# A change to a kernel

A Trainium2 kernel in raw Bass. Each change is traced through the code before it is run; then its result is given, and at the end why.

## The inputs

From the reference program:

~~~python
D_MODEL = 1024
BATCH = 1
SEQ = 1024
DEPTH = 2
MEM_LEN = 256
A_HEADS = 8
A_HEAD_DIM = 64
IDX_HEADS = 4
IDX_DIM = 64
TOPK_MAX = 256
B_HEADS = 4
B_QK_DIM = 64
B_V_DIM = 2 * B_QK_DIM
MIX_WIDTH = A_HEADS * A_HEAD_DIM + B_HEADS * B_V_DIM
MEM_HEADS = 4
MEM_HEAD_DIM = D_MODEL // MEM_HEADS
D_FF = 2816
CONV_WIDTH = 3
ROPE_THETA = 500000.0
ROPE_FRACTION = 4
Q_BLOCK = 128
EPS = 1e-6
SPLITS = (A_HEADS * A_HEAD_DIM, A_HEAD_DIM, A_HEAD_DIM,
          IDX_HEADS * IDX_DIM, IDX_DIM, IDX_HEADS,
          2 * B_HEADS * B_QK_DIM, 2 * B_HEADS * B_QK_DIM, B_HEADS * B_V_DIM)
IN_WIDTH = sum(SPLITS)
kernel_name = 'hybrid_dsa_diffattn_convglu_trunk'
_drawn_inputs = setup_inputs
def setup_inputs(seed: int = 0) -> dict:
    key = jax.random.key(seed)
    ks = jax.random.split(key, 24)
    f32 = jnp.float32
    def nrm(k, shape, scale):
        return jax.random.normal(k, shape, f32) * scale
    def gain(k, shape):
        return 1.0 + 0.02 * jax.random.normal(k, shape, f32)
    offset = jax.random.randint(ks[2], (BATCH, 1), 0, 1024, dtype=jnp.int32)
    positions = offset + jnp.arange(SEQ, dtype=jnp.int32)[None, :]
    return {
        'x': nrm(ks[0], (BATCH, SEQ, D_MODEL), 1.0),
        'mem': nrm(ks[1], (BATCH, MEM_LEN, D_MODEL), 1.0),
        'positions': positions,
        'mix_norm_g': gain(ks[3], (DEPTH, D_MODEL)),
        'w_in': nrm(ks[4], (DEPTH, D_MODEL, IN_WIDTH), D_MODEL ** -0.5),
        'lambda_q1': nrm(ks[5], (DEPTH, B_QK_DIM), 0.1),
        'lambda_k1': nrm(ks[6], (DEPTH, B_QK_DIM), 0.1),
        'lambda_q2': nrm(ks[7], (DEPTH, B_QK_DIM), 0.1),
        'lambda_k2': nrm(ks[8], (DEPTH, B_QK_DIM), 0.1),
        'diff_norm_g': gain(ks[9], (DEPTH, B_V_DIM)),
        'w_out': nrm(ks[10], (DEPTH, MIX_WIDTH, D_MODEL), MIX_WIDTH ** -0.5),
        'mem_attn_norm_g': gain(ks[11], (DEPTH, D_MODEL)),
        'mem_norm_g': gain(ks[12], (DEPTH, D_MODEL)),
        'w_q_mem': nrm(ks[13], (DEPTH, D_MODEL, D_MODEL), D_MODEL ** -0.5),
        'w_kv_mem': nrm(ks[14], (DEPTH, D_MODEL, 2 * D_MODEL), D_MODEL ** -0.5),
        'w_o_mem': nrm(ks[15], (DEPTH, D_MODEL, D_MODEL), D_MODEL ** -0.5),
        'ffn_norm_g': gain(ks[16], (DEPTH, D_MODEL)),
        'w_gate_up': nrm(ks[17], (DEPTH, D_MODEL, 2 * D_FF), D_MODEL ** -0.5),
        'conv_w': nrm(ks[18], (DEPTH, CONV_WIDTH, D_FF), CONV_WIDTH ** -0.5),
        'conv_b': nrm(ks[19], (DEPTH, D_FF), 0.02),
        'w_down': nrm(ks[20], (DEPTH, D_FF, D_MODEL), D_FF ** -0.5),
        'final_norm_g': gain(ks[21], (D_MODEL,)),
    }
def setup_inputs(seed=0):
    import zlib
    import numpy as np
    out = dict(_drawn_inputs(seed))
    spreads = {}
    factors = {'diff_norm_g': 3.555,
     'mem_attn_norm_g': 8.0,
     'mem_norm_g': 8.0,
     'ffn_norm_g': 3.036,
     'conv_b': 4.238,
     'final_norm_g': 2.742}
    for name, (base, spread) in spreads.items():
        noise = np.random.default_rng([zlib.crc32(name.encode()), seed]).standard_normal(out[name].shape)
        drawn = base * np.exp(spread * noise) if base else spread * noise
        out[name] = __import__('jax').numpy.asarray(drawn.astype(out[name].dtype))
    for name, factor in factors.items():
        out[name] = (out[name] * factor).astype(out[name].dtype)
    return out
~~~

## The kernel

This version passes the check below. Parts that the changes do not touch are left out, as marked.

~~~python
from contextlib import ExitStack
import math
import numpy as np
import concourse.bass as bass
from concourse import mybir
DEPTH, T, D, MEM, F = 2, 1024, 1024, 256, 2816
P = 128
KC = D // P
NB = T // P
HALF = 512
A_HEADS, DH, I_HEADS, B_HEADS = 8, 64, 4, 4
TOPK = 256
EPS = 1e-6
NEG = -1.0e30
FG = [4, 8, 5, 5]
NF = F // P
SEL = [qb for qb in range(NB) if (qb + 1) * P > TOPK]
SO = [P * qb * (qb + 1) // 2 for qb in range(NB)]
SC_W = P * NB * (NB + 1) // 2
HALF_ROT, REST = 8, 48
W_RA, W_RB, W_IQ, W_VA, W_KA = 14 * HALF_ROT, 16 * HALF_ROT, 5 * REST, DH + I_HEADS + REST, DH + I_HEADS
R_RA1, R_RA2, R_IQ = 0, W_RA, 2 * W_RA
R_VA = R_IQ + W_IQ
R_KB = R_VA + W_VA
R_RB1 = R_KB + 8 * REST
R_RB2 = R_RB1 + W_RB
R_QB = R_RB2 + W_RB
R_QA = R_QB + 8 * REST
C_VB = R_QA + 8 * REST
IN_W = C_VB + B_HEADS * P
G_MIX, G_MQ, G_MK, G_FF, G_DIFF = 0, 8, 16, 24, 32
G_CB, G_CW, G_LAM = 33, 33 + NF, 33 + 4 * NF
G_W = G_LAM + 4 * DH
def weight_units():
    u = [("ra", i, KC, W_RA) for i in range(2)] + [("iq", 0, KC, P), ("iq", 1, KC, W_IQ - P), ("va", 0, KC, W_VA)]
    u += [("kb", i, KC, P) for i in range(3)] + [("rb", i, KC, W_RB) for i in range(2)] + [("qb", i, KC, P) for i in range(3)]
    u += [("vb", (p, h), KC // 2, 2 * P) for p in range(2) for h in range(2)]
    u += [("qa", i, KC, P) for i in range(3)]
    u += [("out", m, KC, P) for m in range(KC)]
    u += [("qm", m, KC, P) for m in range(KC)]
    u += [("om", m, KC, P) for m in range(KC)]
    u += [("gate", 0, KC, P), ("up", 0, KC, P)]
    for g, n in enumerate(FG):
        u += [("down", (g, m), n, P) for m in range(KC)]
    return u
UNITS = weight_units()
U = len(UNITS)
U_AT = {(k, i): n for n, (k, i, _, _) in enumerate(UNITS)}
F0 = [sum(FG[:g]) for g in range(len(FG))]
OM, DOWN = U_AT["om", 0], U_AT["down", (0, 0)]
PRODUCTS = [("B22", "a"), ("B11", "b"), ("X3", "a"), ("X4", "b"), ("X1", "c"), ("X6", "a"), ("X7", "b")]
NPR = len(PRODUCTS)
NQ = NPR * (NF - 1)
SUMS = [0, 1, 4, 5, 6]
BLOCKS_AT = {m: [("X6", m)] for m in range(4)}
BLOCKS_AT.update({m: [("X4", m - 4), ("X3", m - 4)] for m in range(4, 7)})
BLOCKS_THEN = [[("X4", 3), ("X3", 3)], [("X1", k) for k in range(4)], [("X7", k) for k in range(4)]]
BLOCKS = sum((BLOCKS_AT[m] for m in range(7)), []) + sum(BLOCKS_THEN, [])
NBL = len(BLOCKS)
N_EARLY = sum(len(BLOCKS_AT[m]) for m in range(7))
def blocks_until(b):
    i = BLOCKS.index(b)
    return i + 1 + KC * (i >= N_EARLY)
RAW_FIRST = [b for b in BLOCKS if b[0] in ("X1", "X3", "X4")]
SUM_FIRST = [b for b in BLOCKS if b[0][0] == "X"]
CHUNK_AT = [0, 1, 2, 3] + [8, 9, 10, 11, 4, 5, 6, 7] + [0, 1, 2, 3, 12] + [13, 8, 9, 10, 11]
SPLIT_AT = {(g - 1, m + KC - FG[g]): F0[g] + m for g in range(1, len(FG)) for m in range(FG[g])}
def parts(n):
    kind, _, kc, _ = UNITS[n]
    return [range(0, kc // 2), range(kc // 2, kc)] if kind == "out" else [range(kc)]
def splits(n, part=-1):
    return sum(len(parts(i % U)) for i in range(n)) + range(len(parts(n % U)))[part] + 1
N_PROJ = U_AT["qa", 2] + 1
FIRST_ROW = {"ra": R_RA1, "iq": R_IQ, "va": R_VA, "kb": R_KB, "rb": R_RB1, "qb": R_QB, "qa": R_QA}
TILES = [n for n in range(N_PROJ) if UNITS[n][0] != "vb"]
TILE_ROW = {}
for _n in TILES:
    TILE_ROW[_n] = FIRST_ROW[UNITS[_n][0]] + sum(UNITS[_m][3] for _m in TILES if _m < _n and UNITS[_m][0] == UNITS[_n][0])
FROM_PSUM = ("qb", "qa")
def section(n):
    return U_AT[UNITS[n][0], 1] + 1 if UNITS[n][0] in ("ra", "rb") else n + 1
def section_tiles(n):
    return TILES.index(n) + 1
TILES_OF = {m: [r for r, n in enumerate(TILES) if section(n) == m] for m in range(N_PROJ + 1)}
VW_AFTER = U_AT["kb", 0]
MEM_AFTER = U_AT["iq", 1]
I_BLOCKS = {U_AT["kb", 0]: [7, 6], U_AT["kb", 1]: [5, 4], U_AT["kb", 2]: [3, 2]}
I_LAST = U_AT["kb", 2]
ROUNDS = {n: 2 for n in range(I_LAST + 2, N_PROJ)}
ROUNDS[section(U_AT["rb", 0])] = 1
for _n in (U_AT["rb", 1], U_AT["vb", (0, 0)], U_AT["vb", (0, 1)], U_AT["vb", (1, 1)]):
    ROUNDS[_n] = 3
STEPS = [(h, NB - 1 - i if h % 2 else i) for h in range(B_HEADS) for i in range(NB)]
STEP_AT = {step: u for u, step in enumerate(STEPS)}
POOL_SPLITS = range(U_AT["qb", 0], N_PROJ + 1)
B_STEPS = [u for u, (_, qb) in enumerate(STEPS) if qb < NB // 2][:32 - sum(ROUNDS.values())]
B_LATE = 3
KV_JOBS = 4 * KC
KV_B = {12: [0], 13: [1], 14: [2], 15: [3], 16: [4], 17: [5], 18: [6], 19: [7], 28: [8], 29: [9], 30: [10], 31: [11]}
KV_A = {1: [12], 2: [13], 3: [14], 4: [15], 5: [16], 6: [17, 18], 7: [19, 20], 8: [21, 22], 9: [23, 24], 10: [25, 26], 11: [27, 28], 12: [29, 30], 13: [31]}
assert sorted(sum(KV_B.values(), []) + sum(KV_A.values(), [])) == list(range(KV_JOBS))
KV_SLOT = (N_PROJ + 1) % 2
assert U % 2 == 0
def b_events():
    ev = []
    steps = STEPS
    for u in range(len(steps) + 3):
        if u < len(steps):
            ev += [("S", *steps[u], 0), ("S", *steps[u], 1)]
        ev += [("KV", j) for j in KV_B.get(u, [])]
        if u >= 3:
            ev.append(("V", *steps[u - 3]))
        if 2 <= u < len(steps) + 2:
            ev.append(("T", *steps[u - 2]))
    return ev
def a_units():
    return [(qb, g) for qb in reversed(range(NB)) for g in range(2)]
def layer_jobs(l):
    j = []
    for n in range(N_PROJ):
        kind, i, _, _ = UNITS[n]
        if kind != "vb":
            j.append(("unit", n))
        elif i[1] == 0:
            j += [("VB", i[0], 0), ("VB", i[0], 1)]
        j += [("ssq", 0), ("ssqc", 0)] * (n == 0) + [("TVW",)] * (n == VW_AFTER)
        j += [("TM0", 0), ("TM0", 1)] * (l == 0 and n == MEM_AFTER)
        j += [("I", qb, h) for qb in I_BLOCKS.get(n, []) for h in range(I_HEADS)]
    j += b_events()[:-B_LATE] + a_events()
    j += [("unit", U_AT["out", m]) for m in range(KC)]
    for kind, i in MEMORY:
        if kind == "qm":
            j.append(("unit", U_AT["qm", i]))
        else:
            j += [("ssqc", 1)] if kind == "ssqc" else [(kind, i, 0), (kind, i, 1)]
    j += [("unit", U_AT["om", m]) for m in range(KC)]
    j += [("unit", U_AT["gate", 0]), ("ssq", 2), ("unit", U_AT["up", 0])]
    for f in range(1, NF):
        j += [("GU", f), ("GUc", f)]
    j += [("unit", n) for n in range(DOWN, len(UNITS))]
    return j
OUT_ORDER = [5, 6, 7, 4, 0, 1, 2, 3]
MEMORY = [("qm", 0), ("ssqc", 1), ("qm", 1), ("qm", 2), ("SM", 0), ("qm", 3), ("qm", 4), ("SM", 1), ("qm", 5), ("qm", 6), ("qm", 7)]
MEMORY += [("TM", 0), ("SM", 2), ("VM", 0), ("TM", 1), ("SM", 3), ("VM", 1), ("TM", 2), ("TM", 3), ("VM", 2), ("VM", 3)]
def a_events():
    un = a_units()
    ev = []
    for v in range(len(un) + 2):
        done = v // 2 - 1 if v % 2 and v >= 3 else None
        scores = [("SA", *un[v], i) for i in range(4)] if v < len(un) else []
        turned = a_transposes(*un[v - 1]) if 1 <= v <= len(un) else []
        ev += [("KV", j) for j in KV_A.get(v, [])]
        if v == 0:
            late = b_events()[-B_LATE:]
            ev += scores[:1] + late[:2] + scores[1:3] + late[2:]
        else:
            ev += scores[:3]
        if v == 2:
            ev += [("TB", h) for h in range(2, B_HEADS)]
        if done is not None:
            ev += [("VA", un[2 * done][0], g) for g in range(2)]
        ev += turned[:1] + scores[3:] + turned[1:]
        if v == 1:
            ev += [("TB", h) for h in range(2)]
    return ev
def a_transposes(qb, g):
    return [("TA", qb, g, k) for k in range(0, qb + 1, 2)]
JOBS = [(0, "X", tb) for tb in range(NB)] + [(l, *job) for l in range(DEPTH) for job in layer_jobs(l)]
JOBS += [(DEPTH - 1, "Y", 0), (DEPTH - 1, "ssqc", 3)] + [(DEPTH - 1, "Y", tb) for tb in range(1, NB)]
J = {name: n for n, name in enumerate(JOBS)}
assert len(J) == len(JOBS)
SETS = 4
N_POOL = 3
FIRST_SEL = (B_HEADS - 1) * NB + 4
assert FIRST_SEL > B_STEPS[-1] + 1
BY_VEC, BY_ACT = SEL[:3], SEL[3:]
TAB_STEPS = 12
REFUSED = 16384.0
NORMS = 3
def program(nc, x, mem, pos, cols, gfin, w_in, w_out, w_q, w_kv, w_o, w_gu, w_dn, ident_in, vecs_in, cmask_in, h_spill, qk_spill, v_spill, cs_spill, act_spill, xm_spill, kv_spill, out):
    f32, f32r, i32, i16, u16, u8, i8 = (mybir.dt.float32, mybir.dt.float32r, mybir.dt.int32, mybir.dt.int16, mybir.dt.uint16, mybir.dt.uint8, mybir.dt.int8)
    ALU, ACT, AX = mybir.AluOpType, mybir.ActivationFunctionType, mybir.AxisListType
    ctx = ExitStack()
    with ctx:
        base = (nc.sbuf_base + 63) // 64 * 64
        def at(name, shape, dt, off):
            return nc.alloc_sbuf_tensor_at(name, shape, dt, offset=base + off)
        KB = 1024
        XH, XL, RING, TAB, HB, AB = 0, 32 * KB, 64 * KB, 88 * KB, 96 * KB, 128 * KB
        AB_W = 18496
        CONST = AB + AB_W * 4
        xs_hi = at("xs_hi", [P, KC, T], f32r, XH)
        xs_lo = at("xs_lo", [P, KC, T], f32r, XL)
        pt_a = at("pt_a", [P, 2, NB, HALF], f32, XH)
        p_a = at("p_a", [P, 2, 4, T], f32, XL)
        tok_in = at("tok_in", [P, NB, D], f32, XH)
        y_fin = at("y_fin", [P, KC, T], f32, XH)
        tok_out = at("tok_out", [P, NB, D], f32, XL)
        raw = [at(f"raw{s}", [P, KC * P], f32, RING + 4 * KB * s) for s in range(2)]
        w_hi = [at(f"w_hi{s}", [P, KC * P], f32r, RING + 8 * KB + 4 * KB * s) for s in range(2)]
# ... lines 201 to 287 left out
        def cst(name, shape, dt=f32):
            t = at(name, shape, dt, coff[0])
            coff[0] += (int(np.prod(shape[1:])) * (1 if dt == u8 else 4) + 31) // 32 * 32
            return t
# ... lines 292 to 327 left out
        ps = [ctx.enter_context(nc.psum_tensor(f"ps{s}", [P, T], f32)) for s in range(SETS)]
        sems = {}
        def sem(name):
            sems[name] = ctx.enter_context(nc.semaphore(name))
            return sems[name]
# ... lines 333 to 362 left out
        NR = len(TILES)
# ... lines 364 to 377 left out
        X_MIX, X_OUT, X_QM, X_FF = 0, KC, 2 * KC, 3 * KC
        now = {"layer": 0}
        def after(eng, s, n):
            v = now["layer"] * per_layer[s] + n
            if v > 0:
                eng.wait_ge(s, v)
        def name(job, l=None):
            return (now["layer"] if l is None else l,) + job
        def bank(job):
            return ps[J[name(job)] % SETS]
        def wait_full(eng, job, l=None):
            eng.wait_ge(full[J[name(job, l)] % SETS], J[name(job, l)] // SETS + 1)
        def wait_drained(eng, job, l=None):
            eng.wait_ge(drained[J[name(job, l)] % SETS], J[name(job, l)] // SETS + 1)
        def wait_unit(eng, g):
            l, n = divmod(g, U)
            kind, i, _, _ = UNITS[n]
            if kind == "vb" and i[1] == 0:
                eng.wait_ge(vb_read, per_layer[vb_read] * l + i[0] + 1)
            else:
                wait_full(eng, ("VB", i[0], 1) if kind == "vb" else ("unit", n), l)
        def wait_lows(eng, g, part=-1):
            eng.wait_ge(lo_done, splits(g, part))
# ... lines 401 to 408 left out
        def wait_sum(eng, q):
            if q < 2:
                after(eng, sum_pool, q + 1)
            else:
                after(eng, sum_done, len(SUMS) * (q // NPR) + SUMS.index(q % NPR) - 1)
        def sum_operands(q):
            a = quarters(q // NPR + 1)
            x0, x1, op = {0: ("A11", "A12", ALU.add), 1: ("A21", "A22", ALU.add), 4: ("A11", "A22", ALU.add),
                          5: ("A21", "A11", ALU.subtract), 6: ("A12", "A22", ALU.subtract)}[q % NPR]
            return a[x0], a[x1], op
        def wait_sum_operands(eng, q):
            f, i = q // NPR + 1, q % NPR
            c = len(SUMS) * (f - 1) + SUMS.index(i)
            after(eng, gu_dma[f % 2], 32 * ((f + 1) // 2))
            if c >= 2:
                after(eng, plo_done, NPR * ((c - 2) // len(SUMS)) + SUMS[(c - 2) % len(SUMS)] + 1)
            return w_sum[c % 2][:, :]
        def product_weights(q):
            s = (now["layer"] * U + OM + q % 4 // 2) % 2
            w = slice(HALF * (q % 2), HALF * (q % 2 + 1))
            return w_hi[s][:, w], w_lo[s][:, w]
        def quarters(f):
            gate, up_w = gu_raw[f % 2]
            return {"A11": up_w[:, 0:HALF], "A12": up_w[:, HALF:], "A21": gate[:, 0:HALF], "A22": gate[:, HALF:]}
        def weight_source(q):
            f, i = q // NPR + 1, q % NPR
            if i in SUMS:
                return w_sum[(len(SUMS) * (f - 1) + SUMS.index(i)) % 2][:, :]
            return quarters(f)["A11" if i == 2 else "A22"]
# ... lines 438 to 444 left out
        def h_quarter(k, half):
            return h_t[:, k, HALF * half:HALF * half + HALF]
        def chunk_at(part, f):
            c = CHUNK_AT[f]
            if part == 2 and f < 2:
                return gu_raw[0][f][:, :]
            return (xs_hi, xs_lo, xs_raw)[part][:, c, :] if c < KC else (act_hi, act_lo, act_raw)[part][:, c - KC, :]
        def full_of(job):
            return full[J[name(job)] % SETS]
        def drained_of(job):
            return drained[J[name(job)] % SETS]
        def rows_of(r):
            return slice(0, UNITS[TILES[r]][3])
        def source(r):
            kind, i, _, _ = UNITS[TILES[r]]
            return turned[i] if kind in ("ra", "rb") else y[r % 2]
        def low_keys(b):
            k0 = SO[SEL[b]] - SO[SEL[0]]
            w = (SEL[b] + 1) * P
            return k_low_first[:, 0:w] if b == 0 else k_low_rest[:, k0 - lw:k0 - lw + w]
        def high_keys(b):
            k0 = SO[SEL[b]] - SO[SEL[0]]
            return k_high[:, k0:k0 + (SEL[b] + 1) * P]
        def exps(i):
            i %= 6
            return xbuf[:, i, :] if i < 3 else xmore[:, i - 3, :] if i < 5 else xlast[:, :]
        def pm_at(h, c):
            return pm_odd[c] if h % 2 else pm_even[:, 4 * c:4 * c + 4, :]
        def ptm(h, b):
            return (q_hi[:, b, :], q_lo[:, b, :]) if h % 2 else (xs_hi[:, 6 + b, :], xs_lo[:, 6 + b, :])
        def by_vector(job):
            return job[1] >= 3 and job == a_transposes(job[1], job[2])[-1]
        def evacuate_ta(eng, job, v):
            _, qb, g, k = job
            nk = min(2, qb + 1 - k)
            wait_full(eng, job)
            if qb < NB - 1:
                wait_full(eng, ("VA", qb + 1, g))
            dst, src = pt_a[:, 1 - g, k:k + nk, :].rearrange("p k q -> p (k q)"), bank(job)[:, 0:nk * HALF]
            ins = nc.vector.tensor_copy(dst, src) if by_vector(job) else nc.scalar.activation(dst, src, mybir.ActivationFunctionType.Copy)
            ins.then_inc(drained_of(job), 1)
        block = ctx.enter_context(nc.Block())
        @block.sync
        def _(sp):
            def spill(r):
                n, slot = TILES[r], r % 2
                rows, r0 = rows_of(r), TILE_ROW[n]
                after(sp, qhi_done, r + 1)
                sp.dma_start(qk_spill[0, r0:r0 + rows.stop, :], t_hi[slot][rows, :].bitcast(f32)).then_inc(hi_out[slot], 16)
                after(sp, qlo_done, r + 1)
                sp.dma_start(qk_spill[1, r0:r0 + rows.stop, :], t_lo[slot][rows, :].bitcast(f32)).then_inc(lo_out[slot], 16)
            def wait_spilled(n_tiles):
                for slot in range(2):
                    after(sp, hi_out[slot], 16 * ((n_tiles - slot + 1) // 2))
                    after(sp, lo_out[slot], 16 * ((n_tiles - slot + 1) // 2))
            def load(dst, p0, part, first_rows, heads, done, t):
                for row, n, d in zip(first_rows, (HALF_ROT, HALF_ROT, REST), (0, HALF_ROT, 2 * HALF_ROT)):
                    sp.dma_start(dst[p0 + d:p0 + d + n, :, t].bitcast(f32),
                                 qk_spill[part, row:row + n * heads, t].rearrange("(c r) t -> r c t", r=n)).then_inc(done, 16)
            def load_queries(dst, first_rows, heads, done, t=slice(0, T)):
                for part in range(2):
                    load(dst, DH * part, part, first_rows, heads, done, t)
            def load_keys(dst, first_rows, heads, done):
                for part in range(2):
                    for half in range(2):
                        load(dst[part], DH * half, part, first_rows, heads, done, slice(0, T))
            def load_index():
                after(sp, spill_dma, 16 * KC)
                after(sp, xlo_done, KC)
                sp.wait_ge(rstd_ready, 2 * now["layer"] + 1)
                wait_spilled(4)
                rows, late = (R_RA1 + HALF_ROT, R_RA2 + HALF_ROT, R_IQ + REST), min(I_BLOCKS[VW_AFTER]) * P
                load_keys([k_idx[:, part:part + 1, :] for part in range(2)], (R_RA1, R_RA2, R_IQ), 1, idx_dma)
                load_queries(q_idx[:, :, :], rows, I_HEADS, idx_dma, slice(late, T))
                load_queries(q_idx[:, :, :], rows, I_HEADS, idx_rest, slice(SEL[0] * P, late))
            def load_head(h):
                load_head_keys(h)
                load_head_queries(h)
            def load_head_queries(h):
                k = h % 2
                load_queries(q_b[k][:, :, :], (R_RB1 + 16 * h, R_RB2 + 16 * h, R_QB + 2 * REST * h), 2, stack_dma[k])
            def load_head_keys(h):
                k = h % 2
                load_keys([k_b[k][:, part, :, :] for part in range(2)], (R_RA1 + 48 + 16 * h, R_RA2 + 48 + 16 * h, R_KB + 2 * REST * h), 2,
                          stack_dma[k])
            def load_values(h):
                sp.dma_start(v_pair[:, h % 2, :], v_spill[h, :, :]).then_inc(v_dma[h % 2], 16)
            def load_sparse(h0, h1, done):
                load_queries(q_a[:, h0:h1, :], (R_RB1 + 64 + 8 * h0, R_RB2 + 64 + 8 * h0, R_QA + REST * h0), h1 - h0, done)
            def load_memory_weights(f):
                c0 = P * f
                sp.dma_start(fr[f % 2][:, :].rearrange("p (k c) -> p k c", c=P),
                             w_kv[now["layer"], :, c0:c0 + P].rearrange("(k p) c -> p k c", p=P)).then_inc(fr_dma[f % 2], 16)
            def memory_done(f):
                wait_drained(sp, ("KV", 2 * f))
                wait_drained(sp, ("KV", 2 * f + 1))
                sp.dma_start(kv_spill[f, :, :], kv_st[:, f % 2, :]).then_inc(kv_out[f % 2], 16)
                if f + 2 < 2 * KC:
                    load_memory_weights(f + 2)
            def load_later_head(h):
                wait_full(sp, ("S", *STEPS[(h - 1) * NB - 1], 1))
                load_head(h)
                wait_full(sp, ("V", *STEPS[(h - 1) * NB - 1]))
                load_values(h)
            def attention_loads():
                wait_full(sp, ("unit", N_PROJ - 1))
                wait_spilled(NR)
                load_head(1)
                sp.wait_ge(xm_out, 16 * DEPTH)
                for b in range(2):
                    sp.dma_start(xm[b][:, :], xm_spill[now["layer"], b, :, :]).then_inc(xm_dma, 16)
                for f in range(2):
                    load_memory_weights(f)
                load_later_head(2)
                for f in range(2):
                    memory_done(f)
                load_sparse(0, 4, qa_dma)
                load_later_head(3)
                load_sparse(4, 7, qa_dma)
                after(sp, thr_done, 1)
                load_keys([k_a[:, part:part + 1, :] for part in range(2)], (R_RA1 + 40, R_RA2 + 40, R_VA + W_KA), 1, qa_dma)
                for f in range(2, 4):
                    memory_done(f)
                after(sp, ab_ready, B_HEADS * NB - 2)
                load_sparse(7, 8, qa_last)
                for f in range(4, 2 * KC):
                    memory_done(f)
            def pair_used(f):
                after(sp, plo_done, NPR * (f - 1) + 5)
                wait_sum(sp, NPR * f - 1)
            def load_pair(f):
                for tile, c0 in zip(gu_raw[f % 2], (P * f, F + P * f)):
                    sp.dma_start(tile[:, :].rearrange("p (k c) -> p k c", c=P),
                                 w_gu[now["layer"], :, c0:c0 + P].rearrange("(k p) c -> p k c", p=P)).then_inc(gu_dma[f % 2], 16)
            def store_act(f):
                after(sp, ga_done, f + 1)
                sp.dma_start(act_spill[f, :, :], cv[:, f % 2, :]).then_inc(act_out[f % 2], 16)
            def load_act(f):
                after(sp, alo_done, max(f + 1 - KC, 0))
                sp.dma_start(chunk_at(2, f), act_spill[f, :, :]).then_inc(act_in[f % KC], 16)
            def load_pairs():
                wait_lows(sp, now["layer"] * U + DOWN - 1)
                load_pair(1)
                for f in range(1, NF - 1):
                    pair_used(f)
                    if f + 2 < NF:
                        load_pair(f + 2)
                    else:
                        for k in range(2):
                            after(sp, act_out[k], 16 * ((NF - 2) // 2 - k))
                            load_act(k)
                    store_act(f - 1)
            def load_first_group():
                wait_full(sp, ("GUc", NF - 1))
                for f in range(2, FG[0]):
                    load_act(f)
                store_act(NF - 2)
            for tb in range(NB):
                sp.dma_start(tok_in[:, tb, :], x[0, tb * P:(tb + 1) * P, :]).then_inc(x_dma[tb], 16)
            for g in range(DEPTH * U):
                l, n = divmod(g, U)
                kind, i, kc, c = UNITS[n]
                now["layer"] = l
                s = g % 2
                if kind == "down":
                    grp, col = i
                    src = w_dn[l, F0[grp] * P:(F0[grp] + kc) * P, col * P:(col + 1) * P]
                elif kind == "vb":
                    src = w_in[l, kc * P * i[1]:kc * P * (i[1] + 1), C_VB + c * i[0]:C_VB + c * (i[0] + 1)]
                elif n < N_PROJ:
                    src = w_in[l, :, TILE_ROW[n]:TILE_ROW[n] + c]
                else:
                    tensor, c0 = {"out": (w_out, P * i), "qm": (w_q, P * i),
                                  "om": (w_o, P * i), "gate": (w_gu, P * i), "up": (w_gu, F + P * i)}[kind]
                    src = tensor[l, :, c0:c0 + c]
                if n == DOWN:
                    load_pairs()
                if n == N_PROJ + 1:
                    for m in (N_PROJ - 1, N_PROJ):
                        for r in TILES_OF[m]:
                            spill(r)
                    after(sp, v_out, 16)
                    attention_loads()
                    wait_full(sp, ("KV", KV_JOBS - 3))
                if n in (DOWN, DOWN + 1):
                    pair_used(NF - 1)
                elif g >= 2:
                    wait_lows(sp, g - 2)
                sp.dma_start(raw[s][:, 0:kc * c].rearrange("p (k c) -> p k c", c=c),
                             src.rearrange("(k p) c -> p k c", p=P)).then_inc(w_dma[s], 16)
                if g == 1:
                    for tb in range(NB - SETS, NB):
                        wait_drained(sp, ("X", tb))
                    for k in range(KC):
                        sp.dma_start(h_spill[k, :, :], h_t[:, k, :]).then_inc(spill_dma, 16)
                if n == OM + KC - 2:
                    load_pair(2)
                if n == DOWN + 1:
                    load_first_group()
                if DOWN + 2 <= n < DOWN + 6:
                    if n == DOWN + 4:
                        wait_full(sp, ("GU", NF - 1))
                    for f in range(F0[1] + 2 * (n - DOWN - 2), F0[1] + 2 * (n - DOWN - 1)):
                        load_act(f)
                if n == DOWN + 6:
                    store_act(NF - 1)
                    for k in range(2):
                        after(sp, act_out[k], 8 * NF)
                for grp in (2, 3):
                    if n == U_AT["down", (grp - 1, 0)] + 1:
                        wait_full(sp, ("unit", U_AT["down", (grp - 2, KC - 1)]))
                        for f in range(F0[grp], F0[grp] + FG[grp]):
                            load_act(f)
                if g >= 4 and UNITS[(g - 4) % U][0] == "down":
                    prev, (grp, k) = (g - 4) // U, UNITS[(g - 4) % U][1]
                    if prev < DEPTH - 1 and grp == len(FG) - 1:
                        wait_drained(sp, ("unit", (g - 4) % U), prev)
                        sp.dma_start(h_spill[k, :, :], h_t[:, k, :]).then_inc(spill_dma, 16)
                for r in TILES_OF.get(n - 2, []) if n <= N_PROJ else ():
                    spill(r)
                if n == section(U_AT["iq", 1]) + 2:
                    load_index()
                    if l == 0:
# ... lines 668 to 707 left out
            def first_sum(q):
                dst, (x0, x1, op) = wait_sum_operands(pool, q), sum_operands(q)
                nc.gpsimd.tensor_tensor(dst, x0, x1, op).then_inc(sum_pool, 1)
            def scale_up(f):
                wait_drained(pool, ("GU", f))
                nc.gpsimd.tensor_tensor(up[:, 0:HALF], up[:, 0:HALF], rstd_f[:, 0:HALF], ALU.mult).then_inc(scaled, 1)
# ... lines 714 to 721 left out
            def normalise_probabilities():
                for v, (qb, g) in enumerate(a_units()):
                    n = (qb + 1) * P
                    for i in range(N_POOL):
                        after(pool, rca_ready, 4 * v + i + 1)
                        nc.gpsimd.tensor_scalar(p_a[:, g, i, 0:n], p_a[:, g, i, 0:n], rca[:, v % 2, i:i + 1], None, ALU.mult).then_inc(pa_pool, 1)
# ... lines 728 to 746 left out
        def _(act):
            now["layer"] = 0
            A = nc.scalar.activation
# ... lines 750 to 771 left out
            def gained(l, at, k):
                A(xs_hi[:, k, :], h_t[:, k, :], ACT.Copy, scale=packs[:, l, at + k:at + k + 1]).then_inc(xhi_done, 1)
            def root(i):
                job = ("ssq", i)
                wait_full(act, job)
                A(rstds[i][:, :], bank(job)[:, :], ACT.Ln, scale=1.0 / D, bias=eps[:, 0:1]).then_inc(drained_of(job), 1)
                wait_drained(act, job)
                A(rstds[i][:, :], rstds[i][:, :], ACT.Exp, scale=-0.5).then_inc(rstd_ready, 1)
# ... lines 780 to 901 left out
                def values(p):
                    dst = (v_pair, vt)[p]
                    after(act, idx_done, len(SEL) * I_HEADS)
                    after(act, qlo_done, section_tiles(U_AT["rb", 1]))
                    for i in range(2):
                        job = ("VB", p, i)
                        wait_full(act, job)
                        for j in range(4):
                            tb = 4 * i + j
                            ins = A(dst[:, :, tb * P:(tb + 1) * P], bank(job)[:, 2 * P * j:2 * P * (j + 1)].rearrange("p (h d) -> p h d", d=P),
                                    ACT.Copy, scale=rcol[:, tb:tb + 1])
                        ins.then_inc(drained_of(job), 1)
# ... lines 914 to 950 left out
                def root_heads():
                    for step in STEPS[-4:]:
                        wait_drained(act, ("V", *step))
                    A(ssb[:, :], ssb[:, :], ACT.Sqrt, scale=1.0 / P, bias=eps[:, 0:1]).then_inc(root_done, 1)
# ... lines 955 to 1075 left out
                def chunk_hi(f):
                    after(act, act_in[f % KC], 16 * (f // KC + 1))
                    A(chunk_at(0, f), chunk_at(2, f), ACT.Copy).then_inc(ahi_done, 1)
                def gate_conv(f):
                    after(act, gate_done, f + 1)
                    if f >= 2:
                        after(act, act_out[f % 2], 16 * (f // 2))
                    A(cv[:, f % 2, :], gs[:, 2:T + 2], ACT.Identity, scale=pack[:, G_CW + 2 * NF + f:G_CW + 2 * NF + f + 1],
                      bias=pack[:, G_CB + f:G_CB + f + 1]).then_inc(gate_c, 1)
                def gate_silu(f):
                    after(act, conv_done, 2 * f + 2)
                    A(cv[:, f % 2, :], cv[:, f % 2, :], ACT.Silu).then_inc(silu_done, 1)
# ... lines 1088 to 1159 left out
        def _(dve):
            now["layer"] = 0
            V = nc.vector
            step = [0]
            def link(ins):
                step[0] += 1
                ins.then_inc(dve_step, 1)
                dve.wait_ge(dve_step, step[0])
                return step[0]
            def mark(ins):
                step[0] += 1
                ins.then_inc(dve_step, 1)
                return step[0]
            def add_square(N, k):
                dve.wait_ge(sq_done, KC * N + k + 1)
                if k > 1:
                    dve.wait_ge(acc_done, 7 * N + k - 1)
                V.tensor_tensor(acc[:, :], acc[:, :], sq[:, k % 2, :], ALU.add).then_inc(acc_done, 1)
            def gained_low(l, at, hi_at, k):
                dve.wait_ge(xhi_done, l * per_layer[xhi_done] + hi_at + k + 1)
                V.scalar_tensor_tensor(xs_lo[:, k, :], h_t[:, k, :], packs[:, l, at + k:at + k + 1], xs_hi[:, k, :].bitcast(f32),
                                       ALU.mult, ALU.subtract).then_inc(xlo_done, 1)
# ... lines 1182 to 1219 left out
            def wait_src(r):
                after(dve, src_done, r + 1)
# ... lines 1222 to 1225 left out
            def tab(ins):
                tw[0] += 1
                ins.then_inc(tab_step, 1)
                dve.wait_ge(tab_step, tw[0])
# ... lines 1230 to 1266 left out
            for l in range(DEPTH):
# ... lines 1268 to 1277 left out
                def query_scales():
                    dve.wait_ge(rcol_ready, l + 1)
                    mark(V.tensor_scalar(qs[:, :], rcol[:, :], DH ** -0.5, None, ALU.mult))
                    mark(V.tensor_scalar(nqs[:, :], rcol[:, :], -DH ** -0.5, None, ALU.mult))
                def first_masks():
                    link(V.memset(score[:, 0:SO[SEL[0]]], 0.0))
                    for qb in range(SEL[0]):
                        mark(V.tensor_copy(score[:, SO[qb] + qb * P:SO[qb] + (qb + 1) * P], cmask))
                bits = [(half, bit) for half in range(2) for bit in range(15, -1, -1)]
                at = {"round": 0}
                def first_probe(half):
                    at["probe"] = mark(V.memset(probe[:, :], (0.0 if half == 0 else 32768.0) - 0.5))
                def offer():
                    dve.wait_ge(dve_step, at["probe"])
                    dve.sem_inc(probe_done, 1)
                def bases():
                    half, bit = bits[at["round"]]
                    d = float(2 ** (bit - 1)) if bit else 0.0
                    dve.wait_ge(dve_step, at["probe"])
                    at["base"] = mark(V.tensor_scalar(base_p[:, :], probe[:, :], d, None, ALU.add))
# ... lines 1298 to 1328 left out
                def lower_keys():
                    for j, (b, qb) in enumerate(reversed(list(enumerate(SEL)))):
                        after(dve, low_done, j + 1)
                        at["probe"] = mark(V.scalar_tensor_tensor(low_keys(b), high_keys(b), top[:, b:b + 1], low_keys(b), ALU.is_equal, ALU.mult))
                    first_probe(1)
# ... lines 1334 to 1340 left out
                def search_round(between=None):
                    start_round()
                    if between:
                        between()
                    next_probes()
# ... lines 1346 to 1354 left out
                def low_parts(n):
                    for r in TILES_OF[n]:
                        low_part(r)
# ... lines 1358 to 1440 left out
                    else:
                        ins = V.tensor_scalar(s, s, NEG, None, ALU.mult)
                    chosen[b] = mark(ins)
                def keep_memory(j):
                    f, b = divmod(j, 2)
                    wait_full(dve, ("KV", j))
                    after(dve, kv_out[f % 2], 16 * (f // 2))
                    V.tensor_copy(kv_st[:, f % 2, P * b:P * b + P], bank(("KV", j))[:, 0:P]).then_inc(drained_of(("KV", j)), 1)
                for u in range(B_HEADS * NB + 1):
                    if u == 1:
                        after(dve, v_out, 16)
                    if u < B_HEADS * NB:
                        for j in KV_B.get(u - 1, []):
                            keep_memory(j)
                    if u < B_HEADS * NB:
                        h, qb = STEPS[u]
                        n = (qb + 1) * P
                        for c in range(2):
                            job = ("S", h, qb, c)
                            wait_full(dve, job)
                            V.tensor_scalar(exps(2 * u + c)[:, 0:n], bank(job)[:, 0:n], nqs[:, qb:qb + 1], None, ALU.mult, ALU.min,
                                            accum_out=nbb[:, u % 2, c:c + 1]).then_inc(drained_of(job), 1)
                    if u:
                        w = (STEPS[u - 1][1] + 1) * P
                        after(dve, exb_done, 2 * u)
                        k = (u - 1) % 2
                        link(V.reciprocal(rcb[:, u - 1, :], smb[:, k, :]))
                        link(V.scalar_tensor_tensor(ratio[:, k:k + 1], smb[:, k, 0:1], lam[:, l:l + 1], rcb[:, u - 1, 1:2], ALU.mult, ALU.mult))
                        e0, e1 = exps(2 * u - 2)[:, 0:w], exps(2 * u - 1)[:, 0:w]
                        V.scalar_tensor_tensor(e0, e1, ratio[:, k:k + 1], e0, ALU.mult, ALU.add).then_inc(ab_ready, 1)
                    if u - 1 in B_STEPS:
                        next_probes()
                    if u in B_STEPS:
                        start_round()
                    if u - 1 == B_STEPS[-1]:
                        threshold()
                    if u - FIRST_SEL in range(5):
                        selection(len(SEL) - 1, u - FIRST_SEL)
                    if u == B_HEADS * NB:
                        for j in KV_B.get(u - 1, []):
                            keep_memory(j)
                units = a_units()
                def normalise(v, i):
                    qb, g = units[v]
                    n = (qb + 1) * P
                    after(dve, exa_done, 4 * v + i + 1)
                    if v >= 2 and i < N_POOL:
                        after(dve, pa_pool, N_POOL * (v - 2) + i + 1)
                    V.reciprocal(rca[:, v % 2, i:i + 1], sma[:, v % 2, i:i + 1]).then_inc(rca_ready, 1)
                def scale_probabilities(v, i):
                    qb, g = units[v]
                    n = (qb + 1) * P
                    after(dve, rca_ready, 4 * v + i + 1)
                    V.tensor_scalar(p_a[:, g, i, 0:n], p_a[:, g, i, 0:n], rca[:, v % 2, i:i + 1], None, ALU.mult).then_inc(pa_dve, 1)
                def scale_head(h):
                    if h == 0:
                        after(dve, root_done, 1)
                        link(V.reciprocal(rsb[:, :], ssb[:, :]))
                    V.tensor_tensor(out_b[:, h, :, :], out_b[:, h, :, :], rsb[:, h * NB:(h + 1) * NB].unsqueeze(2).to_broadcast([P, NB, P]),
                                    ALU.mult).then_inc(rsm_done, 1)
                prev = None
                for ev in a_events():
                    v = units.index((ev[1], ev[2])) if ev[0] in ("SA", "TA", "VA") else None
                    if ev[0] == "SA":
                        _, qb, g, i = ev
                        n = (qb + 1) * P
                        if v >= 2 and i == 0:
                            wait_full(dve, a_transposes(*units[v - 2])[-1])
                        if i == 0 and g == 0 and qb in SEL:
                            dve.wait_ge(dve_step, chosen[SEL.index(qb)])
                        wait_full(dve, ev)
                        V.tensor_tensor_reduce(out=p_a[:, g, i, 0:n], in0=bank(ev)[:, 0:n], in1=score[:, SO[qb]:SO[qb] + n],
                                               scale=1.0, scalar=-3.0e38, op0=ALU.add, op1=ALU.max,
                                               accum_out=mxa[:, v % 2, i:i + 1]).then_inc(drained_of(ev), 1)
                        if prev:
                            normalise(*prev)
                        wait_drained(dve, ev)
                        V.tensor_scalar(nba[:, v % 2, i:i + 1], mxa[:, v % 2, i:i + 1], nqs[:, qb:qb + 1], None, ALU.mult).then_inc(nba_ready, 1)
                        if prev and prev[1] >= N_POOL:
                            scale_probabilities(*prev)
                        prev = (v, i)
                        first = 1 if qb == NB - 1 else 3
                        if qb - 1 in SEL and first <= 4 * g + i < first + 5:
                            if (v, i) == (0, first):
                                wait_full(dve, ("T", *STEPS[-1]))
                            selection(SEL.index(qb - 1), 4 * g + i - first)
                        if v == 1:
                            scale_head(i)
                    elif ev[0] == "TA" and by_vector(ev):
                        evacuate_ta(dve, ev, v)
                    elif ev[0] == "KV":
                        if prev:
                            normalise(*prev)
                            if prev[1] >= N_POOL:
                                scale_probabilities(*prev)
                            prev = None
                        keep_memory(ev[1])
                    if ev == ("SA",) + units[-1] + (3,):
                        normalise(*prev)
                        scale_probabilities(*prev)
                wait_full(dve, a_transposes(*units[-1])[-1])
                for n, k in enumerate(OUT_ORDER):
                    after(dve, xhi_done, KC + n + 1)
                    V.tensor_tensor(xs_lo[:, k, :], mixed[:, k, :], xs_hi[:, k, :].bitcast(f32), ALU.subtract).then_inc(xlo_done, 1)
                def residual(n, m):
                    job = ("unit", n)
                    wait_full(dve, job)
                    V.tensor_tensor(h_t[:, m, :], h_t[:, m, :], bank(job)[:, :], ALU.add).then_inc(drained_of(job), 1)
                for m in range(KC - 1):
                    after(dve, back_dma[OUT_ORDER.index(m) % 2], 16 * (OUT_ORDER.index(m) // 2 + 1))
                    residual(U_AT["out", m], m)
                    if m >= 3:
                        add_square(NORMS * l + 1, m - 2)
                    if m in (4, 5):
                        for i, k in enumerate((0, 4)):
                            after(dve, kvhi_done, 2 * (m - 4) + i + 1)
                            V.tensor_tensor((km_lo, vm_lo)[m - 4][:, k:k + 4, :], kv_raw[:, m - 4, k:k + 4, :],
                                            (km_hi, vm_hi)[m - 4][:, k:k + 4, :].bitcast(f32), ALU.subtract).then_inc(kvlo_done, 1)
                for k in (KC - 3, KC - 2):
                    add_square(NORMS * l + 1, k)
                for k in range(KC - 1):
                    gained_low(l, G_MQ, 2 * KC, k)
                after(dve, back_dma[OUT_ORDER.index(KC - 1) % 2], 16 * (OUT_ORDER.index(KC - 1) // 2 + 1))
                residual(U_AT["out", KC - 1], KC - 1)
                gained_low(l, G_MQ, 2 * KC, KC - 1)
                add_square(NORMS * l + 1, KC - 1)
                def mem_max(h):
                    for c in range(2):
                        job = ("SM", h, c)
                        wait_full(dve, job)
                        link(V.reduce_max(mxm[:, c, :], bank(job)[:, :].rearrange("p (q k) -> p q k", k=MEM), AX.X))
                        V.tensor_tensor(nbm[:, c, :], mxm[:, c, :], nqs_m[:, 4 * c:4 * c + 4], ALU.mult).then_inc(nbm_ready, 1)
                def mem_normalise(h):
                    for c in range(2):
                        wait_drained(dve, ("SM", h, c))
                        link(V.reciprocal(rcm[:, c, :], smm[:, c, :]))
                        V.tensor_tensor(pm_at(h, c)[:, :, :], pm_at(h, c)[:, :, :], rcm[:, c, :].unsqueeze(2).to_broadcast([P, 4, MEM]),
                                        ALU.mult).then_inc(pm_ready, 1)
                for kind, i in MEMORY:
                    if kind == "qm":
                        job = ("unit", U_AT["qm", i])
                        after(dve, qmhi_done, i + 1)
                        V.tensor_tensor(q_lo[:, i % 4, :], bank(job)[:, :], q_hi[:, i % 4, :].bitcast(f32), ALU.subtract).then_inc(drained_of(job), 1)
                        if i in (3, 5):
                            mem_normalise(i // 2 - 1 if i == 3 else 1)
                    elif kind == "ssqc":
                        after(dve, rcolm_ready, 1)
                        mark(V.tensor_scalar(qs_m[:, :], rcol_m[:, :], 1.0 / 16.0, None, ALU.mult))
                        link(V.tensor_scalar(nqs_m[:, :], rcol_m[:, :], -1.0 / 16.0, None, ALU.mult))
                    elif kind == "SM":
                        mem_max(i)
                    elif kind == "TM":
                        for b in range(2):
                            after(dve, pthi_done, 2 * i + b + 1)
                            hi, lo = ptm(i, b)
                            V.tensor_tensor(lo, bank(("TM", i, b))[:, :], hi.bitcast(f32), ALU.subtract).then_inc(drained_of(("TM", i, b)), 1)
                    else:
                        for d in range(2):
                            job = ("VM", i, d)
                            after(dve, xhi_done, 3 * KC + 2 * i + d + 1)
                            V.tensor_tensor(xs_lo[:, 2 * i + d, :], bank(job)[:, :], xs_hi[:, 2 * i + d, :].bitcast(f32),
                                            ALU.subtract).then_inc(drained_of(job), 1)
                        if i < 2:
                            mem_normalise(i + 2)
                def sum_blocks(blocks):
                    for b in blocks:
                        kind, k = b
                        if b not in SUM_FIRST:
                            continue
                        dst = block_at(2, b)
                        if b in RAW_FIRST:
                            after(dve, xraw_done, RAW_FIRST.index(b) + 1)
                            kk, half, op = {"X1": (4 + k, 1, ALU.add), "X3": (k, 1, ALU.subtract), "X4": (4 + k, 0, ALU.subtract)}[kind]
                            ins = V.scalar_tensor_tensor(dst, h_quarter(kk, half), packs[:, l, G_FF + kk:G_FF + kk + 1], dst, ALU.mult, op)
                        else:
                            if kind == "X7":
                                if k < 3:
                                    after(dve, up_read, 4 + k + 1)
                                else:
                                    wait_full(dve, ("unit", U_AT["up", 0]))
                            kk = k if kind == "X6" else 4 + k
                            ins = V.tensor_tensor(dst, h_quarter(kk, 0), h_quarter(kk, 1), ALU.add)
                        ins.then_inc(xsum_done, 1)
                def low_blocks(blocks):
                    for b in blocks:
                        kind, k = b
                        after(dve, xhi_done, 4 * KC + blocks_until(b))
                        hi, src = block_at(0, b).bitcast(f32), block_at(2, b)
                        at = {"X6": G_FF + k, "X7": G_FF + 4 + k}.get(kind)
                        if at is None:
                            ins = V.tensor_tensor(block_at(1, b), src, hi, ALU.subtract)
                        else:
                            ins = V.scalar_tensor_tensor(block_at(1, b), src, packs[:, l, at:at + 1], hi, ALU.mult, ALU.subtract)
                        ins.then_inc(xlo_done, 1)
                def product_sum(q):
                    if q % NPR not in SUMS or q >= NQ:
                        return
                    dst, (x0, x1, op) = wait_sum_operands(dve, q), sum_operands(q)
                    V.tensor_tensor(dst, x0, x1, op).then_inc(sum_done, 1)
                def product_lo(q):
                    if q >= NQ:
                        return
                    hi, lo = product_weights(q)
                    after(dve, phi_done, q + 1)
                    V.tensor_tensor(lo, weight_source(q), hi.bitcast(f32), ALU.subtract).then_inc(plo_done, 1)
                def chunk_lo(f):
                    after(dve, ahi_done, f + 1)
                    V.tensor_tensor(chunk_at(1, f), chunk_at(2, f), chunk_at(0, f).bitcast(f32), ALU.subtract).then_inc(alo_done, 1)
# ... lines 1649 to 1756 left out
        def _(pe):
            now["layer"] = 0
            M = nc.tensor.matmul
            def claim(job):
                j = J[name(job)]
                if j >= SETS:
                    pe.wait_ge(drained[j % SETS], j // SETS)
                return ps[j % SETS]
# ... lines 1765 to 1814 left out
            def sum_squares(dst, src, rows=slice(0, P)):
                for a in (0, HALF):
                    ins = M(dst[rows, a:a + HALF], ones[:, rows], src[:, a:a + HALF], start=True, stop=True)
                return ins
            def ssq(i):
                job = ("ssq", i)
                dst = claim(job)
                pe.wait_ge(acc_done, 7 * (NORMS * now["layer"] + i + 1))
                sum_squares(dst, acc).then_inc(full_of(job), 1)
# ... lines 1824 to 1830 left out
            def turn(job, src, tb):
                dst = claim(job)
                for k in range(KC):
                    ins = nc.tensor.transpose(dst[:, k * P:(k + 1) * P], src(k), ident)
                ins.then_inc(full_of(job), 1)
            def scores(dst, q, k_hi, k_lo, n, last=True):
                for a in range(0, n, HALF):
                    b = min(a + HALF, n)
                    M(dst[:, a:b], q, k_hi[:, a:b], start=True, stop=False)
                    ins = M(dst[:, a:b], q, k_lo[:, a:b], start=False, stop=last or b < n)
                return ins
# ... lines 1842 to 1883 left out
                def turn_differences(dst, h, qb):
                    u = STEP_AT[h, qb]
                    after(pe, ab_ready, u + 1)
                    for k in range(qb + 1):
                        ins = nc.tensor.transpose(dst[:, k * P:(k + 1) * P], exps(2 * u)[:, k * P:(k + 1) * P], ident)
                    return ins
# ... lines 1890 to 2044 left out
def kernel(x, mem, positions, mix_norm_g, w_in, lambda_q1, lambda_k1, lambda_q2, lambda_k2, diff_norm_g, w_out,
# ... lines 2046 to 2049 left out
    def fm(v):
        v = np.asarray(v)
        return np.swapaxes(v.reshape(v.shape[:-1] + (-1, P)), -1, -2)
    def rep(v):
        v = np.asarray(v)
        return np.repeat(v[:, None, :], P, axis=1)
# ... lines 2056 to 2062 left out
    def columns(names, a, b):
        return [heads[k][:, a:b].reshape(-1) for k in names]
# ... lines 2065 to 2080 left out
    args = [nc.dram_tensor(k, a.shape, mybir.dt.from_np(a.dtype), kind="ExternalInput").ap() for k, a in arrays.items()]
    spill = nc.dram_tensor("h_spill", (KC, P, T), mybir.dt.float32, kind="Internal").ap()
    qk_spill = nc.dram_tensor("qk_spill", (2, C_VB, T), mybir.dt.float32, kind="Internal").ap()
    v_spill = nc.dram_tensor("v_spill", (B_HEADS, P, T), mybir.dt.float32, kind="Internal").ap()
    act_spill = nc.dram_tensor("act_spill", (NF, P, T), mybir.dt.float32, kind="Internal").ap()
    xm_spill = nc.dram_tensor("xm_spill", (DEPTH, 2, P, D), mybir.dt.float32, kind="Internal").ap()
    kv_spill = nc.dram_tensor("kv_spill", (2 * KC, P, MEM), mybir.dt.float32, kind="Internal").ap()
    out = nc.dram_tensor("out", (1, T, D), mybir.dt.float32, kind="ExternalOutput").ap()
    cs_spill = nc.dram_tensor("cs_spill", (P, 2, T), mybir.dt.float32, kind="Internal").ap()
# ... lines 2090 to 2093 left out
~~~

## The check

Each version is built for the chip and then run in the instruction-level simulator with its race detector on. The run must end, and the outputs must be finite and agree with the reference within bounds. A version can fail by a data race, a semaphore race, a deadlock, NaN or inf, wrong values, a read of memory that it has not written, or a refusal by the build. The simulator fills memory that was never written with NaN and refuses most reads of bytes that still belong to an earlier tile.

## Change 1, to the kernel above

~~~diff
--- before.py
+++ after.py
@@ -97,7 +97,7 @@
 B_LATE = 3
 KV_JOBS = 4 * KC
 KV_B = {12: [0], 13: [1], 14: [2], 15: [3], 16: [4], 17: [5], 18: [6], 19: [7], 28: [8], 29: [9], 30: [10], 31: [11]}
-KV_A = {1: [12], 2: [13], 3: [14], 4: [15], 5: [16], 6: [17, 18], 7: [19, 20], 8: [21, 22], 9: [23, 24], 10: [25, 26], 11: [27, 28], 12: [29, 30], 13: [31]}
+KV_A = {1: [12, 13, 14], 2: [15, 16, 17], 8: [18, 19], 10: [20, 21], 12: [22, 23], 14: [24, 25], 15: [26, 27], 16: [28, 29, 30, 31]}
 assert sorted(sum(KV_B.values(), []) + sum(KV_A.values(), [])) == list(range(KV_JOBS))
 KV_SLOT = (N_PROJ + 1) % 2
 assert U % 2 == 0
@@ -556,15 +556,15 @@
                 for f in range(2):
                     load_memory_weights(f)
                 load_later_head(2)
-                for f in range(2):
+                for f in range(0, 2):
+                    memory_done(f)
+                load_later_head(3)
+                for f in range(2, 4):
                     memory_done(f)
                 load_sparse(0, 4, qa_dma)
-                load_later_head(3)
                 load_sparse(4, 7, qa_dma)
                 after(sp, thr_done, 1)
                 load_keys([k_a[:, part:part + 1, :] for part in range(2)], (R_RA1 + 40, R_RA2 + 40, R_VA + W_KA), 1, qa_dma)
-                for f in range(2, 4):
-                    memory_done(f)
                 after(sp, ab_ready, B_HEADS * NB - 2)
                 load_sparse(7, 8, qa_last)
                 for f in range(4, 2 * KC):
@@ -1538,6 +1538,7 @@
                     if ev == ("SA",) + units[-1] + (3,):
                         normalise(*prev)
                         scale_probabilities(*prev)
+                        prev = None
                 wait_full(dve, a_transposes(*units[-1])[-1])
                 for n, k in enumerate(OUT_ORDER):
                     after(dve, xhi_done, KC + n + 1)
~~~

### Trace

1. Hunks, in order.
   - `KV_A` moves memory jobs 12 to 31: v=1 takes 12-14, v=2 takes 15-17, then pairs at 8, 10, 12, 14 and 15, and four at v=16. This shifts `JOBS`, the `J` numbers and the banks `J % SETS`.
   - `attention_loads` now does `memory_done(0..1)`, `load_later_head(3)`, `memory_done(2..3)`, then both sparse loads. This touches `kv_out`, `fr_dma`, `qa_dma`, `stack_dma[1]` and `v_dma[1]`.
   - The Vector stream sets `prev = None` after the last SA.

2. Is each job present once? The new lists hold 3+3+2+2+2+2+2+4 = 20 jobs, 12 to 31, and `KV_B` holds 0 to 11. The assert holds. `a_events` runs v from 0 to `len(un) + 1` = 17, so key 16 is emitted. `J` is built from the same list, so names resolve.

3. Can the sync queue stall on head 3? `load_later_head(3)` waits for S and V of `STEPS[15]`. S 15 is issued at u=15 and V 15 at u=18. Jobs 0 to 3 sit at u=12 to 15, so `memory_done(0)` and `memory_done(1)` close before that. They start weights f=2 and f=3, which jobs 4 to 7 at u=16 to 19 use. V 15 at u=18 comes after jobs 4, 5 and 6; all three have their weights. Head 3 is first used at u=24. No cycle.

4. Do `memory_done(2..3)` wait on a later load? They need jobs 4 to 7, at u≤19, none of which uses `q_a`. They start f=4 and f=5 for jobs 8 to 11 at u=28 to 31. `keep_memory(4)` needs `kv_out[0]` at 16, from `memory_done(0)`; `keep_memory(8)` needs 32, from `memory_done(2)`. Both stores are issued earlier in sync order.

5. Does moving these transfers expose bytes? `memory_done(f)` waits for both products drained before storing `kv_st` and reloading `fr[f % 2]`. The reads of `fr` are left out, but those products consume it. The sparse loads move later and keep their mutual order, so each `qa_dma` increment and total is unchanged. They were already behind `memory_done(1)`; heads 4 to 6 still follow head 3. `k_a` still follows `thr_done`.

6. First trips of the sparse phase. After `ab_ready` 30 the queue issues `load_sparse(7, 8, qa_last)`, then `memory_done(4)` and `memory_done(5)`, starting f=6 and f=7. Jobs 12 to 14 at v=1 need exactly these. `memory_done(6)` follows job 13 and starts f=8 for jobs 16 and 17 at v=2. `keep_memory(16)` needs `kv_out[0]` at 64, the fourth even-slot store, f=6. Job 17 uses f=8 as well. No job needs a later one.

7. Middle and last trips. Jobs 18 and 19 (f=9) at v=8 need `memory_done(7)`, closed by jobs 14 and 15. At v=16, jobs 28 and 29 need f=14, started after job 25 at v=14; jobs 30 and 31 need f=15, started after job 27 at v=15. `keep_memory(30)` needs `kv_out[1]` at 112, seven odd-slot stores through f=13.

8. Does the Vector stream normalise twice at v=16? The KV branch calls `normalise(*prev)` whenever `prev` is set. The last SA already normalised (15,3); repeating it would scale `p_a` again and add increments. The new `prev = None` makes that branch skip. At v=1, 2, 8 and so on, the first KV clears `prev` and SA 0 has its `if prev` guard.

9. Banks at the end: v=15 finishes VA, VA, TA, SA3, then jobs 28 to 31. These claim the four banks in that order. SA3 is drained by Vector before job 28 is handled there; TA(0,0) and the VAs are not Vector's in this range. Their ScalarE evacuation order is not fully printed. `claim` protects data in every case.

10. Could the later job 31 collide with out unit 1, which shares the weight slot? The raw load for `N_PROJ + 1` follows `attention_loads`, whose `memory_done(15)` waits for jobs 30 and 31 drained. The extra wait on job 29 is then redundant. A split waiting for that load cannot overwrite weights still in use. If ScalarE or Pool placed that split before v=16, a cycle would form, but those lines are left out and the printed Vector stream has none.

11. Left out: the ScalarE and Tensor loops over the attention events, and `project_memory`. If either indexes `KV_A` by v up to 15 only, jobs 28 to 31 would stall. No printed line shows this.

12. No printed fault was found. The riskiest access is the `p_a` scaling around the v=16 jobs, closed by `prev = None`; weight reuse is closed by the drained waits in `memory_done`. A pass is forecast, with an unseen-stream deadlock as the main remaining risk.

Verdict before the run: it passes the check (chance of passing: 70 in 100).

### Result

The version passed the check. It also gave the right result on a Trainium2 chip.

## Why change 1 passed

A near version failed with a data race:

~~~text
RaceCondition: Single-core race (core 0)
WRITE(rca_185) without proper synchronization with prior op READ(rca_185) which is DVE instruction #913, but this WRITE is only synchronized with DVE instructions through #912.
Prior Instruction I-8652 : DVE TensorScalarPtr wait:S[rca_ready]>=64 out=[dt.float32@p_a_52_set+7168:[[8192, 128], [1, 128]]] in=[dt.float32@p_a_52_set+7168:[[8192, 128], [1, 128]], dt.float32@rca_185_set+7:[[8, 128], [1, 1]]] op0=AluOpType.mult reverse0=False op1=AluOpType.bypass reverse1=False apply_transpose=False is_tensor_scalar_addr=False is_scalar_tensor_tensor=False is_tensor_tensor_scan=False negate_second_output=False  update:S[pa_dve]++1
[cut]
~~~

From that version to this one:

~~~diff
--- before.py
+++ after.py
@@ -1539,4 +1539,5 @@
                         normalise(*prev)
                         scale_probabilities(*prev)
+                        prev = None
                 wait_full(dve, a_transposes(*units[-1])[-1])
                 for n, k in enumerate(OUT_ORDER):
~~~

The easiest place to break was the Vector stream at v=16. `KV_A` now puts jobs 28 to 31 there, after the last SA event, v=15, i=3. That event ends with `normalise(*prev)` and `scale_probabilities(*prev)`. If `prev` stayed (15, 3), the KV branch would run both again. The added `prev = None` makes its `if prev` false, leaving only `keep_memory`.

The near version lacked exactly this line. Its message fits: `rca[:, v % 2, i:i + 1]` gives offset 1*4+3 = 7 (`rca_185_set+7`), the scale waits for `rca_ready` at 4*15+3+1 = 64, and `p_a` offset 7168 is g=1, i=3. The scale read `rca` as DVE #913; the repeated reciprocal wrote it while synchronised only through #912. For i=3, `normalise` waits only for `exa_done`, already at 64. The rule, from the message, is that a Vector rewrite must be ordered after the prior Vector read. The second scaling and its effect on values were not run.

Before the change the last `KV_A` key was 13, so no KV event followed the last SA, and the stale `prev` was never used. The weight and store counts also hold: job 30 needs `kv_out[1]` at 112, after the seven odd stores through f=13.

The trace in hindsight. The forecast was right. Step 8 decided it: it found the repeat at v=16 and the line that skips it. It named double scaling and extra increments, but not the unordered rewrite of `rca` that the near version's run reported. The recounts in steps 2, 3, 4, 6 and 7 hold: 20 jobs, V 15 at u=18 after job 6, 64 and 112 for `kv_out`. Steps 5, 9, 10 and 11 rest partly on left-out lines: the reads of `fr`, the split for out unit 1, ScalarE's evacuation order and the streams' loops over the attention events. The pass settles the doubt about a stall there in this version.

To carry over. When events are moved past the last one that sets a carried variable such as `prev`, check that the final flush also clears it; otherwise the handler repeats the flush, and its rewrite may not be ordered after the earlier read.
